# A change to a kernel

A Trainium2 kernel in raw Bass. Each change is traced through the code before it is run; then its result is given, and at the end why.

## The inputs

From the reference program:

~~~python
D_MODEL = 1024
BATCH = 1
SEQ = 512
DEPTH = 1
DEC_BATCH = 8
DEC_SEQ = 1
PAST_LEN = 4096
PAGE_SIZE = 128
CHUNK = 128
A_HEADS = 8
A_HEAD_DIM = D_MODEL // A_HEADS
A_WIDTH = A_HEADS * A_HEAD_DIM
B_HEAD_DIM = 64
B_HEADS = D_MODEL // B_HEAD_DIM
B_WIDTH = B_HEADS * B_HEAD_DIM
W_LORA = 64
A_LORA = 64
G_LORA = 128
SHIFT_WIDTH = 3 * B_WIDTH + W_LORA + A_LORA + G_LORA
OFF_U = 0
OFF_V = A_WIDTH
OFF_SHIFT = 2 * A_WIDTH
OFF_GATE_A = OFF_SHIFT + SHIFT_WIDTH
OFF_GATE_B = OFF_GATE_A + D_MODEL
IN_COLS = OFF_GATE_B + D_MODEL
N_GROUPS = 4
EXPERTS_PER_GROUP = 8
N_EXPERTS = N_GROUPS * EXPERTS_PER_GROUP
TOP_K = 2
D_EXPERT = 256
RMS_EPS = 1e-6
LN_EPS = 1e-5
GN_EPS = 64e-5
kernel_name = 'hybrid_sgu_rwkv7_hmoe_step'
~~~

The reference program's inputs, by name, type and shape:

~~~text
x_prompt: float32 [1, 512, 1024]
x_sample: float32 [8, 1, 1024]
state_wkv: float32 [1, 8, 16, 64, 64]
state_shift: float32 [1, 8, 3328]
norm_mix_w: float32 [1, 1024]
w_in: float32 [1, 1024, 7424]
sgu_ln_w: float32 [1, 8, 128]
sgu_ln_b: float32 [1, 8, 128]
sgu_w_s: float32 [1, 8, 128, 128]
sgu_b: float32 [1, 8, 128]
rwkv_mu: float32 [1, 3328]
w_lora_up: float32 [1, 64, 1024]
w_bias: float32 [1, 1024]
a_lora_up: float32 [1, 64, 1024]
a_bias: float32 [1, 1024]
g_lora_up: float32 [1, 128, 1024]
k_k: float32 [1, 1024]
k_a: float32 [1, 1024]
r_k: float32 [1, 16, 64]
lnx_w: float32 [1, 16, 64]
lnx_b: float32 [1, 16, 64]
proj_a: float32 [1, 1024, 1024]
proj_b: float32 [1, 1024, 1024]
w_out: float32 [1, 1024, 1024]
norm_ffn_w: float32 [1, 1024]
router_group: float32 [1, 1024, 4]
router_group_bias: float32 [1, 4]
router_expert: float32 [1, 1024, 32]
router_expert_bias: float32 [1, 32]
moe_w_gate: float32 [1, 32, 1024, 256]
moe_w_up: float32 [1, 32, 1024, 256]
moe_w_down: float32 [1, 32, 256, 1024]
norm_final_w: float32 [1024]
~~~

## The kernel

This version passes the check below. Parts that the changes do not touch are left out, as marked.

~~~python
import math
from collections import namedtuple
from contextlib import ExitStack
import concourse.bass as bass
from concourse import mybir
F32 = mybir.dt.float32
I32 = mybir.dt.int32
ALU = mybir.AluOpType
ACT = mybir.ActivationFunctionType
AX = mybir.AxisListType
P = 128
D = 1024
NK = D // P
TP = 512
TS = 8
# ... lines 16 to 19 left out
NP = D // P
# ... lines 21 to 47 left out
GATES_AHEAD = [("gate", 0), ("gate", 1)] + [(kind, n + 2 * (kind == "gate")) for n in range(NP - 2) for kind in ("branch", "gate")] \
    + [("branch", NP - 2), ("branch", NP - 1)]
class Steps:
    def __init__(self, eng, sem, base=0):
        self.eng, self.sem, self.n, self.base = eng, sem, 0, base
# ... lines 53 to 67 left out
        step.did(eng.scalar_tensor_tensor(out=t, in0=t, scalar=-0.5, in1=x, op0=ALU.mult, op1=ALU.mult))
        step.wait()
        step.did(eng.scalar_tensor_tensor(out=y, in0=t, scalar=1.5, in1=y, op0=ALU.add, op1=ALU.mult))
# ... lines 71 to 92 left out
        step.did(eng.affine_select(out=view, in_=view, compare_op=op, fill=fill, base=base,
                                   pattern=pattern, channel_multiplier=cm))
# ... lines 95 to 129 left out
    step.did(eng.scalar_tensor_tensor(out=out, in0=diff[:, :], scalar=mu, in1=cols[:, 1:T + 1],
                                      op0=ALU.mult, op1=ALU.add))
# ... lines 132 to 147 left out
Blocks = namedtuple("Blocks", "b11 b12 b21 b22 t1 t2 t3 t4")
Rows = namedtuple("Rows", "a11 a12 a21 a22 s1 s2 s3 s4")
# ... lines 150 to 158 left out
def weight_sums(eng, w, sem, done):
    eng.tensor_tensor(w.t3, w.b22, w.b12, ALU.subtract).then_inc(sem, 1)
    eng.wait_ge(sem, done + 1)
    eng.tensor_tensor(w.t1, w.b12, w.b11, ALU.subtract).then_inc(sem, 1)
    eng.wait_ge(sem, done + 2)
    eng.tensor_tensor(w.t2, w.b22, w.t1, ALU.subtract).then_inc(sem, 1)
# ... lines 165 to 184 left out
def product(eng, bank, w, x, first=True, last=True):
    for k in range(NK // 2):
        ins = eng.matmul(bank[:, 0:TH], w[:, k, :], x[:, k, :], start=(first and k == 0), stop=(last and k == NK // 2 - 1),
                         skip_group_check=True)
    return ins
def w_cols(w_in, at):
    return w_in[0, :, at].rearrange("(k p) c -> p k c", p=P)
def phase_inputs(nc, m, a):
    ctx, sb, ps, sem = open_phase(nc)
    with ctx:
# ... lines 195 to 233 left out
        s_vec, s_sq, s_ms, s_rstd, s_scaled, s_xt, s_xe, s_zero, s_table, s_vt, s_ve, s_shift, s_ident, s_const = \
            (sem("t_" + n) for n in ("vec", "sq", "ms", "rstd", "scaled", "xt", "xe", "zero", "table", "vt", "ve", "shift",
# ... lines 236 to 249 left out
        def _(eng):
# ... lines 251 to 259 left out
            eng.tensor_tensor(x.s1, x.a21, x.a22, ALU.add).then_inc(s_row_sums, 1)
            eng.wait_ge(s_row_sums, 1)
            eng.tensor_tensor(x.s2, x.s1, x.a11, ALU.subtract).then_inc(s_row_sums, 1)
# ... lines 263 to 549 left out
def phase_chunks(nc, m, a):
    ctx, sb, ps, sem = open_phase(nc)
    with ctx:
# ... lines 553 to 606 left out
        def _(eng):
# ... lines 608 to 628 left out
            def turn_bk_v(c, g):
# ... lines 630 to 633 left out
                elif g == 1:
# ... lines 635 to 738 left out
            product(eng, m.psv[:, 0], first_v[:, 0:NK // 2, :], x.a11, last=False).then_inc(m.s_hp, 1)
            eng.wait_ge(s_t2, 2 * (NK // 2))
            product(eng, m.psv[:, 1], m.t2_first, x.s2, last=False).then_inc(m.s_hp, 1)
# ... lines 742 to 910 left out
            for h in range(2):
                load_uv(eng, m, a, h, h)
            eng.wait_ge(s_sh_e, 1)
            eng.dma_start(a["new_shift_prompt"][0, 0].rearrange("(c p) -> c p", p=P), sh[0:NSH, 0, :]).then_inc(s_out, 16)
            eng.dma_start(a["new_shift_sample"][0, 0:2].rearrange("t (c p) -> (t c) p", p=P), sh[NSH:3 * NSH, 0, :]).then_inc(s_out, 16)
            for n in range(1, 3):
                eng.dma_start(a["new_shift_sample"][0, 3 * n - 1:3 * n + 2].rearrange("t (c p) -> (t c) p", p=P), sh[:, n, :])\
                   .then_inc(s_out, 16)
            eng.wait_ge(s_sto, G)
            eng.dma_start(a["new_wkv_prompt"][0, 0].rearrange("(n e) i j -> i n e j", e=2),
                          sto[:, :, :].rearrange("i n (e j) -> i n e j", e=2)).then_inc(m.s_wkv, 16)
            eng.wait_ge(s_out, 64)
def phase_gating(nc, m, a):
    ctx, sb, ps, sem = open_phase(nc)
    with ctx:
        lnw = sb("uv_lnw", [P, D])
        lnb = sb("uv_lnb", [P, D])
        sbias = sb("uv_sb", [P, D])
        gv = sb("uv_gv", [P, 2, T])
        gu = sb("uv_gu", [P, 2, T])
        vn = sb("uv_vn", [P, NT, P])
        vns = sb("uv_vns", [TS, D])
        st = sb("uv_st", [P, NT + 1, 6])
        mv = sb("uv_mv", [P, NT + 1, 2])
        lnv = sb("uv_lnv", [P, NT + 1])
        rstd = sb("uv_rstd", [P, NT + 1])
        eps = sb("uv_eps", [P, 1])
        pause = sb("uv_pause", [P, 1])
        T1 = sb("uv_T1", [P, 2, 8, HD])
        dots = sb("uv_dots", [P, 2, HD])
        dot = sb("uv_dot", [P, 2])
        bank_x, bank_y = m.psv[:, 0], m.psv[:, 1]
        bank_w = ps("uv_psw3", [P, 512])
        pst = ps("uv_pst", [P, 512])
        psx = ps("uv_psx", [P, 512])
        psw = ps("uv_psw", [P, 512])
        pss = ps("uv_pss", [P, 512])
        kept = ps("uv_kept", [P, 512])
        (s_row, s_bias, s_xf, s_gv, s_gu, s_t, s_t1, s_sum, s_mv, s_ln, s_rs, s_vn, s_sp, s_ya, s_step, s_zero, s_eps, s_cv,
         s_ws, s_piece, s_pool) = \
            (sem("u_" + n) for n in ("row", "bias", "xf", "gv", "gu", "t", "t1", "sum", "mv", "ln", "rs", "vn", "sp", "ya", "step",
                                     "zero", "eps", "cv", "ws", "piece", "pool"))
        r, wd, k, v, aa, b = (m.sv[:, n, :] for n in range(6))
        aa_kept, wr_kept = kept[:, 0:HD], kept[:, HD:2 * HD]
        part = lambda j: slice(8 * j, 8 * j + 8)
        over_i = lambda x: x.unsqueeze(1).to_broadcast([P, 8, HD])
        early, late = slice(0, TH), slice(TH, T)
        x = row_blocks(m.xT, m.xS)
        blocks = lambda h: head_blocks(m, h) if h < NP else set_blocks(m, h - NP)
        tile_a = lambda h: gv[:, h % 2, :] if h < NP else m.g[:, 0, 0, :]
        tile_b = lambda h: gu[:, h % 2, :] if h < NP else m.g[:, 0, 1, :]
        block = ctx.enter_context(nc.Block())
        row = lambda ap: ap.rearrange("l h d -> l (h d)").partition_broadcast(P).rearrange("p l d -> p (l d)")
        @block.sync
        def _(eng):
            for t, src in ((lnw, a["sgu_ln_w"]), (lnb, a["sgu_ln_b"])):
                eng.dma_start(t[:, :], row(src)).then_inc(s_row, 16)
# ... lines 968 to 977 stand in the diff
                if 3 <= h < 3 + SETS:
                    load_set(eng, m, a, h - 3)
            eng.wait_ge(s_vn, NP)
            eng.dma_start(a["new_chunk_v_sample"].rearrange("l b t h d -> (l b t) (h d)"), vns[:, :]).then_inc(s_cv, 16)
            eng.wait_ge(s_cv, 16)
        @block.tensor
        def _(eng):
            def turn_v(h):
                eng.wait_ge(s_xf, h + 1)
                eng.wait_ge(s_gv, h + 1)
                if h:
                    eng.wait_ge(s_vn, h)
                for c in range(NT):
                    eng.transpose(pst[:, c * P:(c + 1) * P], gv[:, h % 2, c * P:(c + 1) * P], m.ident[:, :])
                eng.transpose(psx[0:TS, 0:P], gv[:, h % 2, TP:T], m.ident[:, :]).then_inc(s_t, 1)
            def spatial(h):
                eng.wait_ge(s_vn, h + 1)
                if h:
                    eng.wait_ge(s_ya, h)
                for c in range(NT):
                    eng.matmul(pss[:, c * P:(c + 1) * P], vn[:, c, :], m.wst[:, h, :], start=True, stop=True)
# ... lines 999 to 1004 stand in the diff
                    else:
                        eng.wait_ge(m.s_set[0], 16)
                    eng.wait_ge(s_xf, h)
                    product(eng, bank_x, w.b11, x.a11, last=False).then_inc(m.s_hp, 1)
                    turn_v(h - 1)
                    eng.wait_ge(s_ws, ws + 3)
                    eng.wait_ge(s_sum, sums - 1)
                    product(eng, bank_y, w.t2, x.s2, last=False).then_inc(m.s_hp, 1)
                eng.wait_ge(s_t1, h + 1)
                product(eng, bank_x, w.b21, x.a12, first=False).then_inc(m.s_hp, 1)
                if h == 0:
                    eng.wait_ge(s_ws, 1)
                eng.wait_ge(s_sum, sums + 1)
# ... lines 1018 to 1024 stand in the diff
                eng.wait_ge(s_sum, sums + 3)
                product(eng, bank_w, w.b22, x.s4, first=False).then_inc(m.s_hp, 1)
                if h:
                    spatial(h - 1)
            w = set_blocks(m, 1)
            eng.wait_ge(m.s_set[1], 16)
            eng.wait_ge(s_xf, NP + 1)
            product(eng, bank_x, w.b11, x.a11, last=False).then_inc(m.s_prod, 1)
            eng.wait_ge(s_ws, 2 + 4 * (NP + 1))
            eng.wait_ge(s_sum, 5 * NP + 4)
            product(eng, bank_y, w.t2, x.s2, last=False).then_inc(m.s_prod, 1)
        @block.gpsimd
        def _(eng):
            step = Steps(eng, s_pool)
            w = head_blocks(m, 0)
            eng.tensor_tensor(w.t3, w.t2, w.b11, ALU.subtract).then_inc(s_ws, 1)
            eng.tensor_tensor(w.t4, w.b21, w.t2, ALU.subtract).then_inc(s_ws, 1)
            for h in range(NP + 1):
                if h >= 2:
                    eng.wait_ge(s_piece, h - 1)
                    state_update(eng, m, step, h - 2)
                if h + 1 < NP:
                    eng.wait_ge(m.s_uv[(h + 1) % 2], (h + 1) // 2 * 32 + 32)
                else:
                    eng.wait_ge(m.s_set[h + 1 - NP], 16)
                    eng.wait_ge(m.s_hp, 7 * h)
                weight_sums(eng, blocks(h + 1), s_ws, 2 + 4 * h)
        @block.scalar
        def _(eng):
            def root(h):
                eng.wait_ge(s_eps, 1)
                eng.wait_ge(s_mv, h + 1)
                eng.activation(lnv[:, :], mv[:, :, 1], ACT.Ln, bias=eps[:, 0:1]).then_inc(s_ln, 1)
                eng.wait_ge(s_ln, h + 1)
                eng.activation(rstd[:, :], lnv[:, :], ACT.Exp, scale=-0.5).then_inc(s_rs, 1)
            for h in range(NP + 1):
                func = ACT.Gelu_apprx_tanh if h < NP else ACT.Sigmoid
                eng.wait_ge(m.s_hp, 7 * h + 1)
                if 2 <= h < NP:
                    eng.wait_ge(s_t, h - 1)
# ... lines 1065 to 1071 stand in the diff
                eng.wait_ge(s_sum, 5 * h + 5)
                eng.activation(tile_b(h), tile_b(h), func).then_inc(s_gu, 1)
        @block.vector
        def _(eng):
            step = Steps(eng, s_step)
            def do(ins):
                step.did(ins)
                step.wait()
            def state_begin():
                step.did(eng.tensor_copy(aa_kept, aa))
                step.did(eng.tensor_tensor(wr_kept, wd, r, ALU.mult))
                step.did(eng.tensor_tensor(dots[:, 0, :], b, r, ALU.mult))
                do(eng.tensor_tensor(dots[:, 1, :], k, r, ALU.mult))
                do(eng.tensor_reduce(dot[:, :], dots[:, :, :], AX.X, ALU.add))
            def state_products(j):
                old = m.S[:, part(j), :]
                step.did(eng.tensor_tensor(T1[:, 0], old, over_i(aa_kept), ALU.mult))
                step.did(eng.tensor_tensor(T1[:, 1], old, over_i(wr_kept), ALU.mult))
            def state_sums(j):
                step.wait()
                step.did(eng.tensor_reduce(m.sa[:, part(j)], T1[:, 0], AX.X, ALU.add))
                do(eng.tensor_reduce(m.ys[:, part(j)], T1[:, 1], AX.X, ALU.add))
                eng.sem_inc(s_piece, 1)
            def state_end():
                do(eng.scalar_tensor_tensor(out=m.ys[:, :], in0=m.sa[:, :], scalar=dot[:, 0:1], in1=m.ys[:, :],
                                            op0=ALU.mult, op1=ALU.add))
                do(eng.scalar_tensor_tensor(out=m.ys[:, :], in0=v, scalar=dot[:, 1:2], in1=m.ys[:, :],
                                            op0=ALU.mult, op1=ALU.add))
            def turned(c):
                return pst[:, c * P:(c + 1) * P] if c < NT else psx[0:TS, 0:P]
            def rows(c):
                return P if c < NT else TS
            def moments(h):
                eng.wait_ge(s_t, h + 1)
                for c in range(NT + 1):
                    step.did(eng.bn_stats(st[0:rows(c), c, :], turned(c)))
                step.wait()
                eng.memset(pause[:, :], 0.0)
                for c in range(NT + 1):
                    step.did(eng.bn_aggr(mv[0:rows(c), c, :], st[0:rows(c), c, :]))
                step.wait()
                eng.sem_inc(s_mv, 1)
            def centred(h):
                if h == 0:
                    eng.wait_ge(s_row, 32)
                for c in range(NT + 1):
                    step.did(eng.scalar_tensor_tensor(out=turned(c), in0=turned(c), scalar=mv[0:rows(c), c, 0:1],
                                                      in1=lnw[0:rows(c), h * P:(h + 1) * P], op0=ALU.subtract, op1=ALU.mult))
            def normed(h):
                eng.wait_ge(s_rs, h + 1)
                step.wait()
                for c in (NT, *range(NT)):
                    out = vn[:, c, :] if c < NT else vns[:, h * P:(h + 1) * P]
                    ins = eng.scalar_tensor_tensor(out=out, in0=turned(c), scalar=rstd[0:rows(c), c:c + 1],
                                                   in1=lnb[0:rows(c), h * P:(h + 1) * P], op0=ALU.mult, op1=ALU.add)
                ins.then_inc(s_vn, 1)
            def gated(h):
                hs = slice(h * P, (h + 1) * P)
                if h == 0:
                    eng.wait_ge(s_bias, 16)
                eng.wait_ge(s_sp, h + 1)
                step.did(eng.tensor_tensor(pss[:, :].rearrange("p (c t) -> p c t", t=P), pss[:, :].rearrange("p (c t) -> p c t", t=P),
                                           sbias[:, hs].unsqueeze(1).to_broadcast([P, NT, P]), ALU.add))
                step.did(eng.tensor_scalar(psw[:, 0:TS], psw[:, 0:TS], m.w00[:, h:h + 1],
                                           sbias[:, h * P:h * P + 1], ALU.mult, ALU.add))
                step.wait()
                eng.wait_ge(s_gu, h + 1)
                eng.tensor_tensor(m.ya[:, h, 0:TP], pss[:, :], gu[:, h % 2, 0:TP], ALU.mult)
                eng.tensor_tensor(m.ya[:, h, TP:T], psw[:, 0:TS], gu[:, h % 2, TP:T], ALU.mult).then_inc(s_ya, 1)
            def u2(h):
                eng.wait_ge(s_t1, h + 1)
# ... lines 1143 to 1149 stand in the diff
                eng.wait_ge(s_sum, 5 * h + 2)
                eng.tensor_tensor(tile_b(h)[:, late], bank_w[:, 0:TH], tile_b(h)[:, late], ALU.add).then_inc(s_sum, 1)
            def c21(h):
                eng.wait_ge(m.s_hp, 7 * h + 6)
                eng.tensor_tensor(tile_a(h)[:, late], bank_y[:, 0:TH], tile_a(h)[:, late], ALU.add).then_inc(s_sum, 1)
            def c12(h):
                eng.wait_ge(m.s_hp, 7 * h + 7)
                eng.wait_ge(s_sum, 5 * h + 1)
                eng.tensor_tensor(tile_b(h)[:, early], bank_w[:, 0:TH], tile_b(h)[:, early], ALU.add).then_inc(s_sum, 1)
            eng.memset(eps[:, :], LN_EPS).then_inc(s_eps, 1)
            eng.memset(mv[:, :, :], 1.0).then_inc(s_zero, 1)
            eng.wait_ge(s_zero, 1)
            for h in range(NP + 1):
                if h:
                    c12(h - 1)
                if h >= 2:
                    gated(h - 2)
                if h:
                    moments(h - 1)
                u2(h)
                if h:
# ... lines 1171 to 1185 stand in the diff
def load_set(eng, m, a, i):
    kind, pair = GATES_AHEAD[i]
    stage_b, proj = pair >= NP // 2, kind == "branch"
    src = (a["proj_b"] if stage_b else a["proj_a"]) if proj else a["w_in"]
    first = (0 if proj else OFF_GB if stage_b else OFF_GA) + pair % (NP // 2) * 2 * P
    eng.dma_start(m.w_set[:, i % SETS], w_cols(src, slice(first, first + 2 * P))).then_inc(m.s_set[i % SETS], 16)
def phase_merge(nc, m, a):
    ctx, sb, ps, sem = open_phase(nc)
    with ctx:
        og = sb("mg_og", [P, 3, T])
        ogs = sb("mg_ogs", [P, NP, TS])
        sq = sb("mg_sq", [P, TP])
        var = sb("mg_var", [P, 2, TP])
        g = m.g
        t = sb("mg_t", [P, 2, T])
        sqs = sb("mg_sqs", [P, NP, TS])
        vars_ = sb("mg_vars", [P, NP, TS])
        bank_x, bank_y = m.psv[:, 0], m.psv[:, 1]
        bank_w = ps("mg_w", [P, 512])
        psl = m.psA
        psn = [ps(f"mg_psn{n}", [P, 512]) for n in range(2)]
        psq = ps("mg_psq", [P, 512])
        turned, means, squares = psq[:, 0:HD], psq[:, HD:2 * HD], psq[:, 2 * HD:3 * HD]
        by_pair = lambda ap: ap.rearrange("p (n b) -> p n b", b=TS)
        (s_t1, s_sum, s_xg, s_xp, s_g, s_mul, s_mg, s_ws, s_m, s_yc, s_sq, s_v, s_var, s_l, s_og, s_ogs, s_ln, s_rs,
         s_yb, s_step, s_rows) = \
            (sem("m_" + n) for n in ("t1", "sum", "xg", "xp", "g", "mul", "mg", "ws", "m", "yc", "sq", "v", "var", "l",
                                     "og", "ogs", "ln", "rs", "yb", "step", "rows"))
        (s_yst, s_ysr, s_ms, s_ycs, s_sqs, s_vs, s_vars, s_lns, s_rss, s_ybs, s_cv, s_state) = \
            (sem("m_" + n) for n in ("yst", "ysr", "ms", "ycs", "sqs", "vs", "vars", "lns", "rss", "ybs", "cv", "state"))
        y_sample = m.r[:, :, TP:T]
        lo, hi = slice(0, HD), slice(HD, P)
        early, late = slice(0, TH), slice(TH, T)
        n_sets = 2 * NP
        gate_rows = row_blocks(m.xT, m.xS)
        as_sums = lambda flat: flat[:, 0:3 * NK // 2 * TH].rearrange("p (n k t) -> p n k t", n=3, t=TH)
        a_rows = row_blocks(m.ya, as_sums(m.w_lo))
        b_rows = row_blocks(m.r, as_sums(m.wide[1]))
        block = ctx.enter_context(nc.Block())
        def gate_at(i):
            return GATES_AHEAD[i][0] == "gate"
        def rows_of(i):
            kind, q = GATES_AHEAD[i]
            return gate_rows if kind == "gate" else a_rows if q < NP // 2 else b_rows
        def tiles_of(i):
            kind, q = GATES_AHEAD[i]
            if kind == "gate":
                return g[:, q % 3]
            return m.mg[:, 2 * q:2 * q + 2, :] if q < NP // 2 else g[:, (NP - 3) % 3] if q == NP - 1 else t
        def after(kind, i):
            return sum(k == kind for k, _ in GATES_AHEAD[1:i])
        @block.sync
        def _(eng):
            eng.dma_start(m.gf[:, :], a["norm_ffn_w"].partition_broadcast(P).rearrange("p l d -> p (l d)")).then_inc(m.s_rt, 16)
            for name, cols in (("group", slice(0, NG)), ("expert", slice(NG, NG + NE))):
                eng.dma_start(m.rt[:, :, cols], a["router_" + name][0].rearrange("(k p) c -> p k c", p=P)).then_inc(m.s_rt, 16)
                eng.dma_start(m.rb[:, cols], a[f"router_{name}_bias"].partition_broadcast(P).rearrange("p l d -> p (l d)"))\
                   .then_inc(m.s_rt, 16)
            for i in range(SETS, n_sets):
# ... lines 1245 to 1259 left out
        def _(eng):
# ... lines 1261 to 1289 left out
            for i in range(1, n_sets):
# ... lines 1291 to 1294 left out
                if i > 1:
                    eng.wait_ge(m.s_set[i % SETS], 16 * (i // SETS) + 16)
                    if gate_at(i - 1):
                        eng.wait_ge(s_xg, after("gate", i))
                    else:
                        eng.wait_ge(s_xp, after("branch", i))
                    product(eng, bank_x, w.b11, x.a11, last=False).then_inc(m.s_prod, 1)
                    eng.wait_ge(s_ws, ws + 3)
                    eng.wait_ge(s_sum, sums - 1)
                    if i == 2:
                        eng.wait_ge(s_rows, 2)
                    if i == NP + 2:
                        eng.wait_ge(s_rows, 6)
                    product(eng, bank_y, w.t2, x.s2, last=False).then_inc(m.s_prod, 1)
                if p < NP:
                    lora(p)
                if i == 2:
                    sample_turned()
                if i == 3:
                    sample_variance()
                eng.wait_ge(s_t1, i)
                product(eng, bank_x, w.b21, x.a12, first=False).then_inc(m.s_prod, 1)
                eng.wait_ge(s_sum, sums + 1)
                if i == 2:
                    eng.wait_ge(s_rows, 3)
                if i == NP + 2:
                    eng.wait_ge(s_rows, 7)
                product(eng, bank_y, w.t3, x.s3, first=False, last=False).then_inc(m.s_prod, 1)
                if p < NP:
                    variance(p)
                if i > 1:
                    eng.wait_ge(s_sum, sums)
                product(eng, bank_w, w.t1, x.s1, last=False).then_inc(m.s_prod, 1)
                if i == 2:
                    sample_mean()
                if i > 1:
                    eng.wait_ge(s_ws, ws + 4)
                eng.wait_ge(s_sum, sums + 2)
                product(eng, bank_y, w.t4, x.a22, first=False).then_inc(m.s_prod, 1)
                eng.wait_ge(s_sum, sums + 3)
                if i == 2:
                    eng.wait_ge(s_rows, 4)
                if i == NP + 2:
                    eng.wait_ge(s_rows, 8)
                product(eng, bank_w, w.b22, x.s4, first=False).then_inc(m.s_prod, 1)
            eng.wait_ge(m.s_w_out, 16)
            eng.wait_ge(s_og, NP)
            for h in range(2):
                for k in range(NK // 2):
                    last = eng.matmul(m.psA[:, h, :], m.mg[:, k, 0:P], m.w_out_lo[:, k, h * 512:(h + 1) * 512],
                                      start=(k == 0), stop=False, skip_group_check=True)
            last.then_inc(m.s_low0, 1)
        @block.scalar
        def _(eng):
            def inverse_root(p):
                eng.wait_ge(s_var, p + 1)
                eng.activation(var[:, p % 2, :], var[:, p % 2, :], ACT.Ln).then_inc(s_ln, 1)
                if p == 2:
                    eng.wait_ge(s_vars, 1)
                    eng.activation(vars_[:, :, :], vars_[:, :, :], ACT.Ln).then_inc(s_lns, 1)
                eng.wait_ge(s_ln, p + 1)
                eng.activation(var[:, p % 2, :], var[:, p % 2, :], ACT.Exp, scale=-0.5).then_inc(s_rs, 1)
                if p == 2:
                    eng.wait_ge(s_lns, 1)
                    eng.activation(vars_[:, :, :], vars_[:, :, :], ACT.Exp, scale=-0.5).then_inc(s_rss, 1)
            for i in range(1, n_sets):
                (kind, q), dst, p = GATES_AHEAD[i], tiles_of(i), i - 1
# ... lines 1362 to 1368 stand in the diff
                    eng.wait_ge(s_yc, p + 1)
                    if p:
                        eng.wait_ge(s_v, p)
                    eng.activation(sq[:, :], m.r[:, p, 0:TP], ACT.Square).then_inc(s_sq, 1)
                if 1 <= p < NP:
                    inverse_root(p - 1)
                if p < NP:
                    eng.wait_ge(s_l, p + 1)
                    if p >= 3:
                        eng.wait_ge(s_yb, p - 2)
                    eng.activation(split(og[:, p % 3, :]), halves(psl), ACT.Copy).then_inc(s_og, 1)
                    eng.wait_ge(s_og, p + 1)
                    eng.activation(ogs[:, p, :], og[:, p % 3, TP:T], ACT.Copy).then_inc(s_ogs, 1)
                if p == NP - 1:
                    inverse_root(p)
                if p == 1:
                    eng.wait_ge(s_ycs, 1)
                    eng.activation(sqs[:, :, :], y_sample, ACT.Square).then_inc(s_sqs, 1)
                if kind == "gate":
                    eng.wait_ge(m.s_prod, 7 * i - 4)
                    eng.activation(dst[:, 0, early], bank_x[:, 0:TH], ACT.Sigmoid).then_inc(s_xg, 1)
                    eng.wait_ge(s_sum, 5 * i - 1)
                    eng.activation(dst[:, 0, late], dst[:, 0, late], ACT.Sigmoid).then_inc(s_g, 1)
                    eng.wait_ge(s_sum, 5 * i)
                    eng.activation(dst[:, 1, :], dst[:, 1, :], ACT.Sigmoid).then_inc(s_g, 1)
        @block.vector
        def _(eng):
            step = Steps(eng, s_step)
            def do(ins):
                step.did(ins)
                step.wait()
            def centred(p):
                y = m.r[:, p, 0:TP]
                eng.wait_ge(s_m, p + 1)
                eng.scalar_tensor_tensor(out=y, in0=psn[0][:, :], scalar=-1.0 / HD, in1=y, op0=ALU.mult, op1=ALU.add)\
                   .then_inc(s_yc, 1)
            def spread(p):
                eng.wait_ge(s_v, p + 1)
                if p >= 2:
                    eng.wait_ge(s_yb, p - 1)
                eng.tensor_scalar(var[:, p % 2, :], psn[1][:, :], HD * GN_EPS, None, ALU.add).then_inc(s_var, 1)
            def scaled(p):
                y = m.r[:, p, 0:TP]
                eng.wait_ge(s_rs, p + 1)
                step.did(eng.scalar_tensor_tensor(out=y, in0=y, scalar=math.sqrt(HD), in1=var[:, p % 2, :],
                                                  op0=ALU.mult, op1=ALU.mult))
            def with_bonus(p):
                y = m.r[:, p, 0:TP]
                step.wait()
                step.did(eng.scalar_tensor_tensor(out=y, in0=y, scalar=vec(m, "lnx_w")[:, p:p + 1], in1=m.bonus[:, p, 0:TP],
                                                  op0=ALU.mult, op1=ALU.add))
            def gated(p):
                y = m.r[:, p, 0:TP]
                eng.wait_ge(s_og, p + 1)
                step.wait()
                eng.scalar_tensor_tensor(out=y, in0=y, scalar=vec(m, "lnx_b")[:, p:p + 1], in1=og[:, p % 3, 0:TP],
                                         op0=ALU.add, op1=ALU.mult).then_inc(s_yb, 1)
# ... lines 1426 to 1435 left out
                eng.tensor_scalar(vars_[:, :, :], by_pair(squares), HD * GN_EPS, None, ALU.add).then_inc(s_vars, 1)
            def sample_normed():
                row = [P, NP, TS]
                eng.wait_ge(s_rss, 1)
                do(eng.scalar_tensor_tensor(out=y_sample, in0=y_sample, scalar=math.sqrt(HD), in1=vars_[:, :, :],
                                            op0=ALU.mult, op1=ALU.mult))
                do(eng.tensor_tensor(y_sample, y_sample, vec(m, "lnx_w").unsqueeze(2).to_broadcast(row), ALU.mult))
                do(eng.tensor_tensor(y_sample, y_sample, m.bonus[:, :, TP:T], ALU.add))
                do(eng.tensor_tensor(y_sample, y_sample, vec(m, "lnx_b").unsqueeze(2).to_broadcast(row), ALU.add))
            def sample_gated():
                eng.wait_ge(s_ogs, NP)
                do(eng.tensor_tensor(y_sample, y_sample, ogs[:, :, :], ALU.mult))
                eng.sem_inc(s_ybs, 1)
            def first_sum(x):
                eng.tensor_tensor(x.s1, x.a21, x.a22, ALU.add).then_inc(s_rows, 1)
            def second_sum(x, done):
                eng.wait_ge(s_rows, done + 1)
                eng.tensor_tensor(x.s2, x.s1, x.a11, ALU.subtract).then_inc(s_rows, 1)
            def third_sum(x, done):
                eng.wait_ge(s_rows, done + 2)
                eng.tensor_tensor(x.s3, x.a11, x.a21, ALU.subtract).then_inc(s_rows, 1)
            def fourth_sum(x, done):
                eng.wait_ge(s_rows, done + 2)
                eng.tensor_tensor(x.s4, x.a12, x.s2, ALU.subtract).then_inc(s_rows, 1)
            def u2(i):
                dst = tiles_of(i)
                eng.wait_ge(s_t1, i)
                eng.wait_ge(m.s_prod, 7 * i - 5)
                eng.tensor_tensor(dst[:, 1, early], bank_y[:, 0:TH], dst[:, 0, late], ALU.add).then_inc(s_sum, 1)
            def u3(i):
                dst = tiles_of(i)
                eng.wait_ge(m.s_prod, 7 * i - 3)
                eng.tensor_tensor(dst[:, 1, late], bank_y[:, 0:TH], dst[:, 0, late], ALU.add).then_inc(s_sum, 1)
            def c22(i):
                dst = tiles_of(i)
                eng.wait_ge(m.s_prod, 7 * i - 2)
                eng.wait_ge(s_sum, 5 * i - 3)
                eng.tensor_tensor(dst[:, 1, late], bank_w[:, 0:TH], dst[:, 1, late], ALU.add).then_inc(s_sum, 1)
            def c21(i):
                dst = tiles_of(i)
                eng.wait_ge(m.s_prod, 7 * i - 1)
                eng.tensor_tensor(dst[:, 0, late], bank_y[:, 0:TH], dst[:, 0, late], ALU.add).then_inc(s_sum, 1)
            def c12(i):
                dst = tiles_of(i)
                eng.wait_ge(m.s_prod, 7 * i)
                eng.wait_ge(s_sum, 5 * i - 4)
                eng.tensor_tensor(dst[:, 1, early], bank_w[:, 0:TH], dst[:, 1, early], ALU.add).then_inc(s_sum, 1)
            def c11(i):
                q, dst = GATES_AHEAD[i][1], tiles_of(i)
                eng.wait_ge(m.s_prod, 7 * i - 4)
                if q:
                    eng.wait_ge(s_xg, q)
                eng.tensor_tensor(dst[:, 0, early], bank_x[:, 0:TH], g[:, q % 3, 0, early], ALU.mult).then_inc(s_xp, 1)
            def weighted(i):
                q, dst = GATES_AHEAD[i][1], tiles_of(i)
                if q:
                    eng.wait_ge(s_g, 2 * q)
# ... lines 1493 to 1498 stand in the diff
                    eng.wait_ge(s_mul, q + 1)
                    at = 2 * (q - NP // 2)
                    eng.tensor_tensor(m.mg[:, at:at + 2, :], dst[:, :, :], m.mg[:, at:at + 2, :], ALU.add).then_inc(s_mg, 1)
            for i in range(1, n_sets):
                p = i - 1
                if p:
                    c12(i - 1)
                if p < NP:
                    centred(p)
                if p and not gate_at(i - 1):
# ... lines 1509 to 1520 stand in the diff
                    sample_rows()
# ... lines 1522 to 1536 stand in the diff
                    spread(p)
                if not gate_at(i):
                    c11(i)
# ... lines 1540 to 1545 stand in the diff
                    with_bonus(p - 1)
                c21(i)
                if p == 0:
                    fourth_sum(a_rows, 0)
                if 1 <= p < NP:
                    gated(p - 1)
                if p == 1:
# ... lines 1553 to 1558 stand in the diff
            state_update(eng, m, Steps(eng, s_state), NP - 1)
            for i in range(2, n_sets):
                eng.wait_ge(m.s_set[i % SETS], 16 * (i // SETS) + 16)
                if i > 2:
                    eng.wait_ge(m.s_prod, 7 * (i - 2))
                weight_sums(eng, set_blocks(m, i), s_ws, 4 * (i - 2))
def load_gate_up(eng, m, a, x, expert):
    for n, src in enumerate((a["moe_w_gate"], a["moe_w_up"])):
        eng.dma_start(m.wgu[x][:, n], src[0, bass.ds(expert, 1)].rearrange("a (p k) f -> p (a k) f", p=P))\
           .then_inc(m.s_gate_up[x], 16)
def load_down(eng, m, a, x, expert):
    eng.dma_start(m.wd[x][:, :, :], a["moe_w_down"][0, bass.ds(expert, 1)].rearrange("a (k p) c -> p (a k) c", p=P))\
       .then_inc(m.s_down[x], 16)
EMPTY = 1 << 14
PITCH = 1 << 10
def phase_tail(nc, m, a):
    ctx, sb, ps, sem = open_phase(nc)
    NTT = NT + 1
    NL = NG + NE
    with ctx:
        w_hi = m.w_hi
        x2w = sb("tl_x2", [P, NT, D])
        x2s = sb("tl_x2s", [P, D])
        xnT_all = sb("tl_xnT", [P, 2 * NK * P])
        xnTs = sb("tl_xnTs", [P, NK, TS])
        xn = sb("tl_xn", [P, NTT, D])
        ms = sb("tl_ms", [P, NTT])
        rstd = sb("tl_rstd", [P, NTT])
        half = sb("tl_half", [P, NTT])
        slot_rs = sb("ex_slot_rs", [P, NE + EXTRA])
        rs_now = sb("ex_rs_now", [P, 1])
        logits = sb("ro_logits", [P, NTT, NL])
        pr = sb("ro_pr", [P, NE])
        nth = sb("ro_nth", [P, EXTRA])
        val = sb("ro_val", [P, 2, NTT])
        pg = sb("ro_pg", [P, NTT])
        mx = sb("ro_mx", [P, 2])
        q4 = sb("ro_q4", [P, 2, NG])
        top = sb("ro_top", [P, 2, NTT])
        oh = sb("ro_oh", [P, 2, NTT, NE])
        member = sb("ro_member", [P, NTT, NE])
        rk = sb("ro_rk", [P, 2, NTT])
        gx = sb("ro_gx", [P, NTT, NG])
        need = sb("ro_need", [P, NE], I32)
        extra = sb("ro_extra", [P, NE])
        end = sb("ro_end", [P, NE])
        late = sb("ro_late", [P, NE])
        owner = sb("ro_owner", [P, EXTRA])
        lates = sb("ro_lates", [P, 2, NTT])
        rki = sb("ro_rki", [P, 2, NTT], I32)
        blk = sb("ro_blk", [P, 2, NTT], I32)
        spot = sb("ro_spot", [P, 2, NTT], I32)
        low = sb("ro_low", [P, 2, NTT])
        gidx = sb("ex_gidx", [P, NE // 2 + 1], I32)
        xidx = sb("ex_xidx", [P, EXTRA + 1], I32)
        sidx = sb("ex_sidx", [P, NE + EXTRA], I32)
        gidx_now = sb("ex_gidx_now", [P, 1], I32)
        sidx_now = sb("ex_sidx_now", [P, 1], I32)
# ... lines 1617 to 1661 left out
        (s_w, s_o, s_os, s_lo, s_x2, s_sq, s_ms, s_xn, s_t1, s_t2, s_ts, s_te, s_te2, s_tes, s_r, s_lg, s_rts, s_zero,
         s_step) = (sem("o_" + n) for n in ("w", "o", "os", "lo", "x2", "sq", "ms", "xn", "t1", "t2", "ts", "te", "te2",
# ... lines 1664 to 2083 left out
        def _(eng):
# ... lines 2085 to 2090 left out
            def add(j):
                eng.wait_ge(s_x[j], 16)
                if j < NT:
                    eng.wait_ge(s_o, j + 1)
                    row = x2w[:, j, :].rearrange("p (h c) -> p h c", h=2)
                    eng.tensor_tensor(row, pso[j % 2][:, :, :], row, ALU.add).then_inc(s_x2, 1)
                else:
                    eng.wait_ge(s_os, 1)
                    for q in range(4):
                        row = x2s[0:TS, q * 256:(q + 1) * 256]
                        last = eng.tensor_tensor(row, psl[32 * q:32 * q + TS, 0:256], row, ALU.add)
# ... lines 2102 to 2218 left out
            def product(out, scale):
                eng.scalar_tensor_tensor(out=sg[:, out, :], in0=psg[out][:, P:2 * P], scalar=scale, in1=sg[:, out, :],
                                         op0=ALU.mult, op1=ALU.mult).then_inc(s_h, 1)
# ... lines 2222 to 2284 left out
            for k in range(NE):
                eng.wait_ge(s_sg, k + 1)
                product(k % 2, slot_rs[:, k:k + 1])
# ... lines 2288 to 2305 left out
            with eng.Fori(0, n) as q:
# ... lines 2307 to 2310 left out
                product(0, rs_now[:, 0:1])
# ... lines 2312 to 2318 left out
            def sum_up(j):
                n = size[j]
                dst = fx[:, j, :] if j < NT else fxs
                eng.wait_ge(s_fy[j], 16)
                for c in range(2):
                    y = fy[j // 2][:, j % 2, c, :] if j < NT else fys[0:TS, c, :]
                    last = eng.scalar_tensor_tensor(out=dst, in0=y, scalar=m.weight[0:n, c, at[j]:at[j] + 1], in1=dst,
# ... lines 2326 to 2329 left out
            def scaled(i, src, dst, gain):
                n = size[final[i]]
                eng.scalar_tensor_tensor(out=dst, in0=src, scalar=rstd[0:n, i:i + 1], in1=gain, op0=ALU.mult, op1=ALU.mult)\
                   .then_inc(s_fo, 1)
# ... lines 2334 to 2343 left out
            scaled(0, fxs, fxs, gf[0:TS, :])
            root(1, 3)
            sum_up(3)
            scaled(1, psA[:, :, :], by_half(fx[:, 0, :]), by_half(gf[:, :]))
            scaled(2, fx[:, 1, :], fx[:, 1, :], gf[:, :])
            root(3, 5)
            scaled(3, psT[:, :, :], by_half(fx[:, 2, :]), by_half(gf[:, :]))
            scaled(4, fx[:, 3, :], fx[:, 3, :], gf[:, :])
INPUTS = ('x_prompt', 'x_sample', 'state_wkv', 'state_shift', 'norm_mix_w', 'w_in', 'sgu_ln_w', 'sgu_ln_b', 'sgu_w_s',
          'sgu_b', 'rwkv_mu', 'w_lora_up', 'w_bias', 'a_lora_up', 'a_bias', 'g_lora_up', 'k_k', 'k_a', 'r_k', 'lnx_w',
# ... lines 2354 to 2360 left out
def build(nc, a):
# ... lines 2362 to 2364 left out
    m.d_tok = nc.dram_tensor("d_tok", (T, D), F32, kind="Internal").ap()
    m.d_x2 = nc.dram_tensor("d_x2", (T, D), F32, kind="Internal").ap()
    m.d_y2 = nc.dram_tensor("d_y2", (4 * PITCH, D // 2), F32, kind="Internal").ap()
# ... lines 2368 to 2371 left out
    with whole:
        m.s_set = [whole.enter_context(nc.semaphore(f"s_set{x}")) for x in range(SETS)]
        m.s_uv = [whole.enter_context(nc.semaphore(f"s_uv{x}")) for x in range(2)]
        m.s_S = whole.enter_context(nc.semaphore("s_S"))
        m.s_gl = whole.enter_context(nc.semaphore("s_gl"))
        m.s_hp = whole.enter_context(nc.semaphore("s_hp"))
# ... lines 2378 to 2396 left out
        with mixer:
# ... lines 2398 to 2437 left out
            merged, right = scope("right")
# ... lines 2439 to 2448 left out
        with late:
# ... lines 2450 to 2454 left out
            merged.close()
            across.close()
def kernel(**inputs):
# ... lines 2458 to 2462 left out
    for name in INPUTS:
        arrays[f"in_{name}"] = _np.ascontiguousarray(inputs[name])
        a[name] = nc.dram_tensor(f"in_{name}", arrays[f"in_{name}"].shape, F32, kind="ExternalInput").ap()
    for name, shape in OUTPUTS:
        a[name] = nc.dram_tensor(f"out_{name}", shape, F32, kind="ExternalOutput").ap()
# ... lines 2468 to 2470 left out
~~~

## The check

Each version is built for the chip and then run in the instruction-level simulator with its race detector on. The run must end, and the outputs must be finite and agree with the reference within bounds. A version can fail by a data race, a semaphore race, a deadlock, NaN or inf, wrong values, a read of memory that it has not written, or a refusal by the build. The simulator fills memory that was never written with NaN and refuses most reads of bytes that still belong to an earlier tile. The race detector takes semaphore waits and drains, with what follows from them, as order. Queue order serves between TensorE's matmuls and transposes, except in the row-tile case below; on another engine it does not order a compute instruction's write after an earlier compute instruction's read, whatever the distance. It also counts as data races, when nothing orders them, two engines on one PSUM bank and 32-partition quadrant, reads included; two matmuls from different row tiles of one tiling mode into one bank and quadrant; and two Pool instructions in which different Q7 cores both read or both write the same 16 partitions, the cores being counted from each operand's start partition. A wait on an engine's compute instruction covers its earlier compute instructions. Most reads of SBUF or PSUM bytes last written under another tensor's name are refused, padding included.

## Change 1, to the kernel above

~~~diff
--- before.py
+++ after.py
@@ -968,10 +968,11 @@
             for e in range(2):
                 eng.dma_start(m.S[HD * e:HD * (e + 1)],
                               a["state_wkv"][0].rearrange("b (n e) i j -> e (b n) i j", e=2)[e]).then_inc(m.s_S, 16)
-            eng.dma_start(sbias[:, :], row(a["sgu_b"])).then_inc(s_bias, 16)
             for h in range(2, NP):
                 eng.wait_ge(m.s_hp, 7 * (h - 1))
                 load_uv(eng, m, a, h % 2, h)
+                if h == 2:
+                    eng.dma_start(sbias[:, :], row(a["sgu_b"])).then_inc(s_bias, 16)
                 if h == 3:
                     eng.wait_ge(m.s_wkv, 16)
                     eng.dma_start(m.gl[:, :], a["g_lora_up"][0]).then_inc(m.s_gl, 16)
@@ -999,6 +1000,8 @@
                 eng.transpose(psw[:, 0:TS], vns[0:TS, h * P:(h + 1) * P], m.ident[0:TS, 0:TS]).then_inc(s_sp, 1)
             for h in range(NP + 1):
                 w, sums, ws = blocks(h), 5 * h, 4 * h - 2
+                if h == 0:
+                    product(eng, bank_w, w.t1, x.s1, last=False).then_inc(m.s_hp, 1)
                 if h:
                     if h < NP:
                         eng.wait_ge(m.s_uv[h % 2], (h // 2) * 32 + 32)
@@ -1018,7 +1021,7 @@
                 product(eng, bank_y, w.t3, x.s3, first=False, last=False).then_inc(m.s_hp, 1)
                 if h:
                     eng.wait_ge(s_sum, sums)
-                product(eng, bank_w, w.t1, x.s1, last=False).then_inc(m.s_hp, 1)
+                    product(eng, bank_w, w.t1, x.s1, last=False).then_inc(m.s_hp, 1)
                 eng.wait_ge(s_ws, ws + 4)
                 eng.wait_ge(s_sum, sums + 2)
                 product(eng, bank_y, w.t4, x.a22, first=False).then_inc(m.s_hp, 1)
@@ -1065,7 +1068,7 @@
                 eng.activation(tile_a(h)[:, late], bank_x[:, 0:TH], ACT.Copy).then_inc(s_t1, 1)
                 if h:
                     root(h - 1)
-                eng.wait_ge(m.s_hp, 7 * h + 3)
+                eng.wait_ge(m.s_hp, 7 * h + (3 if h else 4))
                 eng.activation(tile_a(h)[:, early], bank_x[:, 0:TH], func).then_inc(s_xf, 1)
                 eng.wait_ge(s_sum, 5 * h + 4)
                 eng.activation(tile_a(h)[:, late], tile_a(h)[:, late], func).then_inc(s_gv, 1)
@@ -1143,7 +1146,7 @@
                 eng.wait_ge(m.s_hp, 7 * h + 2)
                 eng.tensor_tensor(tile_b(h)[:, early], bank_y[:, 0:TH], tile_a(h)[:, late], ALU.add).then_inc(s_sum, 1)
             def u3(h):
-                eng.wait_ge(m.s_hp, 7 * h + 4)
+                eng.wait_ge(m.s_hp, 7 * h + (4 if h else 5))
                 eng.tensor_tensor(tile_b(h)[:, late], bank_y[:, 0:TH], tile_a(h)[:, late], ALU.add).then_inc(s_sum, 1)
             def c22(h):
                 eng.wait_ge(m.s_hp, 7 * h + 5)
@@ -1171,15 +1174,19 @@
                     centred(h - 1)
                     if h == 1:
                         state_begin()
-                        eng.wait_ge(m.s_S, 32)
-                    state_products(h - 1)
+                    else:
+                        state_products(h - 1)
                 u3(h)
                 if h:
                     normed(h - 1)
                 c22(h)
-                if h:
+                if h >= 2:
                     state_sums(h - 1)
                 c21(h)
+                if h == 1:
+                    eng.wait_ge(m.s_S, 32)
+                    state_products(0)
+                    state_sums(0)
             state_end()
             c12(NP)
             gated(NP - 1)
@@ -1362,7 +1369,9 @@
                 eng.wait_ge(m.s_prod, 7 * i - 6)
                 if kind == "gate" and q >= 3:
                     eng.wait_ge(s_mul, q - 2)
-                if kind == "branch" and q > NP // 2:
+                if kind == "branch" and q == NP - 1:
+                    eng.wait_ge(s_mul, NP - 2)
+                elif kind == "branch" and q > NP // 2:
                     eng.wait_ge(s_mg, q - NP // 2)
                 eng.activation(dst[:, 0, late], bank_x[:, 0:TH], ACT.Copy).then_inc(s_t1, 1)
                 if p < NP:
@@ -1493,6 +1502,8 @@
                 eng.wait_ge(s_sum, 5 * i)
                 step.did(eng.tensor_tensor(dst[:, 0, late], dst[:, 0, late], g[:, q % 3, 0, late], ALU.mult))
                 eng.tensor_tensor(dst[:, 1, :], dst[:, 1, :], g[:, q % 3, 1, :], ALU.mult).then_inc(s_mul, 1)
+            def merged(i):
+                q, dst = GATES_AHEAD[i][1], tiles_of(i)
                 if q >= NP // 2:
                     step.wait()
                     eng.wait_ge(s_xp, q + 1)
@@ -1509,12 +1520,11 @@
                     weighted(i - 1)
                 if p == 4:
                     sample_normed()
-                if p == NP:
-                    scaled(p - 1)
-                    sample_gated()
                 if p == NP + 1:
                     third_sum(b_rows, 4)
                 u2(i)
+                if p and not gate_at(i - 1):
+                    merged(i - 1)
                 if p == 0:
                     first_sum(a_rows)
                 if p == 1:
@@ -1522,15 +1532,16 @@
                 if p == 2:
                     sample_spread()
                 if p == NP:
+                    scaled(p - 1)
                     with_bonus(p - 1)
                     gated(p - 1)
-                    eng.wait_ge(s_yb, NP)
-                    first_sum(b_rows)
+                    sample_gated()
                 u3(i)
                 if p == 0:
                     second_sum(a_rows, 0)
                 if p == NP:
-                    second_sum(b_rows, 4)
+                    eng.wait_ge(s_yb, NP)
+                    first_sum(b_rows)
                 if 1 <= p < NP:
                     scaled(p - 1)
                 if p < NP:
@@ -1540,6 +1551,8 @@
                 if p == NP + 1:
                     fourth_sum(b_rows, 4)
                 c22(i)
+                if p == NP:
+                    second_sum(b_rows, 4)
                 if p == 0:
                     third_sum(a_rows, 0)
                 if 1 <= p < NP:
@@ -1553,6 +1566,7 @@
                     sample_centred()
             c12(n_sets - 1)
             weighted(n_sets - 1)
+            merged(n_sets - 1)
             step.wait()
         @block.gpsimd
         def _(eng):
~~~

### Trace

1. Inventory.
- Sync, gating: the `sbias` load (`s_bias`) moves behind `load_uv` of h=2.
- Tensor, gating: at h=0 `product(eng, bank_w, w.t1, x.s1, last=False)` becomes the first product; for h≥1 it keeps its place.
- Scalar: the second read of `bank_x` waits for 4 instead of 3 at h=0. `u3` waits for 5 instead of 4 at h=0.
- Vector, gating: the `s_S` wait and `state_products(0)`, `state_sums(0)` move behind `c21(1)` (`T1`, `m.S`, `m.sa`, `m.ys`, `s_piece`).
- Scalar, merge: branch 7 waits for `s_mul` 6 instead of `s_mg` 3.
- Vector, merge: `merged` is split from `weighted` and runs after `u2`. At p=8, `scaled`, `sample_gated`, `first_sum` and `second_sum` move later. A closing `merged(15)` is added.

2. What is `s_hp` at each h=0 product? The chunk phase issues two: `psv[:, 0]` gives 1 and `psv[:, 1]` gives 2. These are `bank_x` and `bank_y`. The gating phase then gives t1→3, b21→4, t3→5, t4→6, b22→7.
Scalar's Copy waits for 1, and b21 waits for `s_t1` 1. The early activation waits for 4, which is b21 complete. `u2` waits for 2, and t3 waits for `s_sum` 1. `u3` waits for 5, which is t3. `c21` waits for 6, which is t4, and `c12` waits for 7. Every reader matches its product.

3. Is `c22(0)` still right with `7 * h + 5`? It needs t1, which is now value 3, so 5 is more than enough. The next `bank_w` write is b22, behind `eng.wait_ge(s_sum, sums + 3)`, and `c22` is the third increment. While `c22` reads `bank_w`, TensorE can only be at t4 in `bank_y`. There is no bank conflict.
At h=1, `bank_x` is rewritten after `s_xf` 1, and `bank_w` after `s_sum` 5, which is `c12(0)`. For h≥1 the numbering is t3→7h+4, t1→7h+5, as before.

4. Are the operands of the early t1 product ready? It used to follow `s_ws` 1; now it has no wait in this block. The Pool code in this block writes only t3 and t4 of head 0, and no other printed gating line writes its t1, so t1 comes from an earlier phase. `x.s1` does too.
The exact writer of t1 is in left-out lines. The earlier phase must be closed off, since Vector's `eng.memset(eps[:, :], LN_EPS)`, on a tile of a new scope, and Pool's read of `w.t2` also begin here with no wait. The same closure covers the new tensor `uv_psw3`. A dependence on Pool's t3 or t4 does not exist for t1.
The next writer of that t1 is the `load_uv` of h=2; `weight_sums(blocks(2))` comes after it, behind `s_uv[0]` ≥ 64. That load sits behind `s_hp` 7, after all head 0 products.
As for the accumulate bits, the first t1 matmul carries start and clears its own bank. `b22` with `first=False` adds to it, and nothing else writes `bank_w` in between.

5. Can the `sbias` load block something? It is issued once `s_hp` reaches 7. Its reader `gated(0)` runs at h=2 after `c12(1)`, behind `s_bias` 16. Products 3 to 7 wait at most for `s_t1`, `s_ws` and the h=0 sums, none of which needs `sbias`. The h==3 wait for `s_wkv` stands later in the queue. No cycle arises.

6. State pieces. At h=1, `centred(0)` records its steps, then `state_begin` ends with `do`, which waits for them all. `normed(0)` therefore finds its steps complete.
After `c21(1)`: `s_S` 32, two products into `T1`, `step.wait()`, two reductions, and a wait before `s_piece` becomes 1. At h=2 `state_products(1)` rewrites `T1` after the `do` of `state_sums(0)`, so the write after read is ordered. Middle trip h=5 treats piece 4; h=8 treats piece 7. Eight pieces in all, none twice.

7. Does the later `s_piece` 1 stop Pool in a cycle? Pool at h=2 waits for it before `weight_sums(blocks(3))`. `c21(1)` needs `s_hp` 13, so TensorE needs `s_ws` up to 6, made by Pool's h=0 trip. Head 2 needs up to 10, made by Pool's h=1 trip. Both precede Pool's wait. Pool's update of part 0 comes after Vector has read it.

8. Merge indices. `GATES_AHEAD` gives i=10 b4, 11 g6, 12 b5, 13 g7, 14 b6, 15 b7. Branches 4, 5 and 6 use `t`; branch 7 uses `g[:, 2]`, last holding gate 5.
Is `s_mul` 6 enough for branch 7? `weighted(12)` is q=5 and raises `s_mul` to 6 on its second multiply; the first precedes it on Vector, and `c11(12)` does as well. All readers of gate 5 are covered. `merged(12)` reads `t` and `m.mg` only.
Vector's own writes into `g[:, 2]` at i=15 come behind `s_t1` 15, which follows `s_mul` 6.

9. Is `t` protected when the add runs later? b5 waits for `s_mg` 1, from `merged(10)` at i=11. b6 waits for `s_mg` 2, from `merged(12)` at i=13. Both come a trip earlier than needed. `u2(11)`, `u2(13)` and `u2(15)` write `g[:, 0]`, `g[:, 1]` and `g[:, 2]`, so none touches `t` before the add.
Had b7 still waited for `s_mg` 3, `u2(15)` would hang ahead of `merged(14)`; the new wait removes that. The last trip `merged(15)` waits for `s_xp` 8 and `s_mul` 8, both already issued. `merged` does nothing for q<4.
TensorE's final read of `m.mg` blocks 0 to 3 needs merges of b4 and b5; it stands behind i=15 sums from Vector, later than `merged(12)`.

10. The p=8 order, i=9. `scaled(7)` waits for `s_rs` 8, given by Scalar at i=8 after `spread(7)`. `with_bonus` and `gated` each call `step.wait()`. `gated(7)` raises `s_yb` to 8. `sample_gated` writes only tokens 512 to 519 and waits through `do`.
`first_sum(b_rows)` follows `u3(9)` with `s_yb` 8, so both a21 and a22, sample tokens included, are complete.

11. Do the row sums reach TensorE in time? `s_rows` becomes 5 after `u3(9)`, 6 after `c22(9)`, 7 before `u2(10)`, 8 before `c22(10)`. TensorE at i=10 waits for 6, 7 and 8 before s2, s3 and s4. Trip i=9 uses gate rows and none of these.
The a11 product of i=10 precedes the wait for 6, but it holds pairs 0 to 3 of early tokens, gated trips ago. a12, with pair 7, follows the wait for 6. `third_sum` and `fourth_sum` wait for 6, which covers s2.

12. Weighing. No count, bank or buffer disagrees. No operand changes engine or memory kind, and no space grows. The riskiest new access is the unguarded first product into `uv_psw3` reading head 0's t1. It rests on the phase boundary shown by the unguarded `eps` memset, and its reader is closed by `eng.wait_ge(m.s_hp, 7 * h + 5)`. The next risk, branch 7 into `g[:, 2]`, is closed by `eng.wait_ge(s_mul, NP - 2)`. The forecast is that the version passes.

Verdict before the run: it passes the check (chance of passing: 90 in 100).

### Result

The version passed the check.

## Why change 1 passed

A near version deadlocked:

~~~text
DeadlockException: Deadlock detected!
simulate(): machine quiescent with 41 timeline(s) still parked — deadlock:
  core 0 I-8394: parked on SemWait { wait: SyncWait { sync_type: semaphore, id: 128, ant_name: Some("m_t1"), wait_mode: sem_ge_imm, wait_value: Some(15), wait_reg: None }, receive_overhead_ns: 29 }
  core 0 I-8608: parked on SemWait { wait: SyncWait { sync_type: semaphore, id: 134, ant_name: Some("m_mg"), wait_mode: sem_ge_imm, wait_value: Some(3), wait_reg: None }, receive_overhead_ns: 8 }
[cut]
~~~

From that version to this one:

~~~diff
--- before.py
+++ after.py
@@ -1370,5 +1370,7 @@
                 if kind == "gate" and q >= 3:
                     eng.wait_ge(s_mul, q - 2)
-                if kind == "branch" and q > NP // 2:
+                if kind == "branch" and q == NP - 1:
+                    eng.wait_ge(s_mul, NP - 2)
+                elif kind == "branch" and q > NP // 2:
                     eng.wait_ge(s_mg, q - NP // 2)
                 eng.activation(dst[:, 0, late], bank_x[:, 0:TH], ACT.Copy).then_inc(s_t1, 1)
~~~

The split puts the last add after `u2(i)`: `merged(14)` (branch 6) now runs in Vector's trip i=15 behind `u2(15)`. `u2(15)` begins with `eng.wait_ge(s_t1, i)`, i=15, and the fifteenth `s_t1` comes from Scalar's Copy for branch 7. The near version holds that Copy back with `eng.wait_ge(s_mg, q - NP // 2)`, i.e. 3. `s_mg` is raised by `merged(10)`, `merged(12)`, `merged(14)`, so the third raise lies behind the wait that needs the Copy. The message shows both ends: I-8608 parked on `m_mg` 3, likely Scalar, and I-8394 on `m_t1` 15, on Vector or on TensorE, which waits for the same value; it does not say which.

The passing version waits `eng.wait_ge(s_mul, NP - 2)`, 6, raised by `weighted(12)` in trip 13. That is also the right guard. Branch 7 writes `g[:, (NP - 3) % 3]`, slot 2, last held by gate 5, whose readers are `c11(12)` and the multiplies of `weighted(12)`. It does not write `t`, so branch 6's add need not be finished. Branches 5 and 6 do use `t` and keep waits for `s_mg` 1 and 2, raised in trips 11 and 13, so they close no cycle. The rule, a wait whose only signal lies behind it, comes from the code and the message.

On a chip. No chip run of this version is shown, and a pass in the simulator leaves that open.

The trace in hindsight. The forecast was right. Steps 8 and 9 decided it: step 8 showed that `s_mul` 6 covers every reader of gate 5 in slot 2, and step 9 foresaw the near version's hang at `s_mg` 3 with its cycle through `u2(15)`. Recounted, `s_hp` 2 to 7 for head 0, `s_rows` 5 to 8, `s_ws` 6 and 10 and the eight state pieces all agree.



Step 4 rested on left-out lines for who writes head 0's t1, and inferred the phase boundary from other unguarded accesses. The pass settles that doubt for the checker. Step 12 ranked that product above branch 7; the near run shows that the branch 7 wait was the sharper edge.

To carry over. When a change moves a signalling instruction later in one engine's loop, check each wait on that semaphore's value for a path back to an instruction now ahead of it, the last trip included. Where a tile is taken from another buffer, make the wait name the last readers of that buffer.
